# A change to a kernel

A Trainium2 kernel in raw Bass. Each change is traced through the code before it is run; then its result is given, and at the end why.

## The inputs

From the reference program:

~~~python
D_MODEL = 2048
BATCH = 1
SEQ = 256
DEPTH = 1
ATTN_WIDTH = D_MODEL // 2
CONV_WIDTH = D_MODEL - ATTN_WIDTH
D_MIX = ATTN_WIDTH + CONV_WIDTH
DIFF_HEAD_DIM = 64
N_DIFF_HEADS = ATTN_WIDTH // (2 * DIFF_HEAD_DIM)
CONV_KERNEL = 31
Q_BLOCK = 128
PEER_HEADS = 8
PEER_KEYS = 128
N_EXPERTS = PEER_KEYS * PEER_KEYS
PEER_TOPK = 16
PEER_KEY_DIM = 256
PEER_TOK_BLOCK = 64
EPS = 1e-6
IN_COLS = 3 * ATTN_WIDTH + 2 * CONV_WIDTH
kernel_name = "hybrid_diffattn_conformer_peer_block"
_drawn_inputs = setup_inputs
def setup_inputs(seed: int = 0) -> dict:
    key = jax.random.key(seed)
    ks = jax.random.split(key, 24)
    D = D_MODEL
    f32 = jnp.float32
    nrm = lambda k, shape, s: jax.random.normal(k, shape, f32) * s
    gain = lambda k, shape: 1.0 + nrm(k, shape, 0.05)
    return {
        "x": nrm(ks[0], (BATCH, SEQ, D), 1.0),
        "c": nrm(ks[1], (BATCH, D), 1.0),
        "w_ada": nrm(ks[2], (DEPTH, D, 6 * D), 0.2 * D ** -0.5),
        "b_ada": nrm(ks[3], (DEPTH, 6 * D), 0.01),
        "g_pre_mix": gain(ks[4], (DEPTH, D)),
        "g_post_mix": gain(ks[5], (DEPTH, D)),
        "g_pre_ffn": gain(ks[6], (DEPTH, D)),
        "g_post_ffn": gain(ks[7], (DEPTH, D)),
        "w_in": nrm(ks[8], (DEPTH, D, IN_COLS), D ** -0.5),
        "lambda_q1": nrm(ks[9], (DEPTH, DIFF_HEAD_DIM), 0.1),
        "lambda_k1": nrm(ks[10], (DEPTH, DIFF_HEAD_DIM), 0.1),
        "lambda_q2": nrm(ks[11], (DEPTH, DIFF_HEAD_DIM), 0.1),
        "lambda_k2": nrm(ks[12], (DEPTH, DIFF_HEAD_DIM), 0.1),
        "g_subln": gain(ks[13], (DEPTH, 2 * DIFF_HEAD_DIM)),
        "conv_w": nrm(ks[14], (DEPTH, CONV_KERNEL, CONV_WIDTH), CONV_KERNEL ** -0.5),
        "conv_b": nrm(ks[15], (DEPTH, CONV_WIDTH), 0.01),
        "conv_ln_g": gain(ks[16], (DEPTH, CONV_WIDTH)),
        "conv_ln_b": nrm(ks[17], (DEPTH, CONV_WIDTH), 0.01),
        "w_out": nrm(ks[18], (DEPTH, D_MIX, D), D_MIX ** -0.5),
        "peer_wq": nrm(ks[19], (DEPTH, D, PEER_HEADS * PEER_KEY_DIM), D ** -0.5),
        "peer_k1": nrm(ks[20], (DEPTH, PEER_KEYS, PEER_KEY_DIM // 2), (PEER_KEY_DIM // 2) ** -0.5),
        "peer_k2": nrm(ks[21], (DEPTH, PEER_KEYS, PEER_KEY_DIM // 2), (PEER_KEY_DIM // 2) ** -0.5),
        "peer_u": nrm(ks[22], (DEPTH, N_EXPERTS, D), D ** -0.5),
        "peer_v": nrm(ks[23], (DEPTH, N_EXPERTS, D), (PEER_HEADS * PEER_TOPK) ** -0.5),
    }
def setup_inputs(seed=0):
    import zlib
    import numpy as np
    out = dict(_drawn_inputs(seed))
    spreads = {}
    factors = {'g_pre_mix': 3.672,
     'g_post_mix': 4.355,
     'g_post_ffn': 8.0,
     'lambda_q1': 8.0,
     'lambda_k1': 8.0,
     'lambda_k2': 31.777,
     'g_subln': 5.113,
     'conv_b': 8.0,
     'conv_ln_g': 5.733,
     'conv_ln_b': 8.0,
     'lambda_q2': 2.778}
    for name, (base, spread) in spreads.items():
        noise = np.random.default_rng([zlib.crc32(name.encode()), seed]).standard_normal(out[name].shape)
        drawn = base * np.exp(spread * noise) if base else spread * noise
        out[name] = __import__('jax').numpy.asarray(drawn.astype(out[name].dtype))
    for name, factor in factors.items():
        out[name] = (out[name] * factor).astype(out[name].dtype)
    return out
~~~

## The kernel

This version passes the check below. Parts that the changes do not touch are left out, as marked.

~~~python
from contextlib import ExitStack
import math
import concourse.bass as bass
from concourse import mybir
P = 128
D = 2048
T = 256
TD = 192
TS = T - TD
SLICES = P // TS
KC = D // P
HEADS = 8
# ... lines 13 to 26 left out
UNIT = 1024
UCH = UNIT // P
BLOCKS = D // P
PAIRS = HEADS // 2
QK_BLOCKS = 4
SLOTS = 4
# ... lines 33 to 35 left out
class Phase:
    def __init__(self, before, n, per, plain=(), groups=()):
        self.n, self.per, self.plain, self.before, self.groups = n, per, plain, before, groups
        self.s = before.s_end if before else 0
        self.s_end = self.s + n * per
        self.block, self.blocks = self.s // 2, per // 2
# ... lines 42 to 53 left out
PH_MID = Phase(PH_UP, EXPERT_BLOCKS // 32, 16, plain=(7, 15), groups=(30, 31, 4, 11, 12, 13, 14, 15))
PH_THIRD = Phase(PH_MID, EXPERT_BLOCKS // 32, 16, groups=(5, 6, 7, 8, 9, 10, 16, 17))
PH_LAST = Phase(PH_THIRD, EXPERT_BLOCKS // 32, 16, groups=(0, 1, 2, 3, 18, 19, 20, 21))
PH_DOWN = Phase(PH_LAST, EXPERT_BLOCKS // 8, 16)
U_ORDER = [4 * g + i for ph in (PH_UP, PH_MID, PH_THIRD, PH_LAST) for i in range(4) for g in ph.groups]
assert sorted(U_ORDER) == list(range(EXPERT_BLOCKS))
N_A, N_W = 5 * KC, 2 * KC + 6 * PAIRS
W_QKV, W_OUT = KC, KC + 6 * PAIRS
A_GATE, A_FFN = 2 * KC, 3 * KC
MOD_ORDER = list(range(A_GATE))
for p in range(PAIRS):
    MOD_ORDER += [A_GATE + 4 * p, A_GATE + 4 * p + 1] + [A_FFN + p] * (p > 0)
    MOD_ORDER += [A_GATE + 4 * p + 2] + [A_FFN + p] * (p == 0) + [A_GATE + 4 * p + 3]
# ... lines 67 to 78 stand in the diff
MIX_FIRST, MIX_SECOND = (0, 1, 4, 5), (2, 3, 6, 7)
B_UP = PH_UP.block
B_END = B_UP + EXPERT_BLOCKS
GROUPS = EXPERT_BLOCKS // 4
ROWS = PEER_HEADS * TOPK // SLICES
TWO_ROWS, SIX_ROWS = (9, 11, 13, 15), (0, 1, 3, 4, 5, 6, 8, 9, 11, 12, 13, 14)
DOTS = {PH_MID: (TWO_ROWS, ()), PH_THIRD: (SIX_ROWS, SIX_ROWS), PH_LAST: (SIX_ROWS, SIX_ROWS)}
LATE_STEPS, LATE_AT = PH_DOWN.n - 2, 9
DOT_ROWS, DOT_STEPS, first, steps = {}, {}, 0, 0
for ph, (peeled, looped) in DOTS.items():
    DOT_ROWS[ph], DOT_STEPS[ph] = first, steps if peeled else steps - 1
    first += len(peeled) // 2 + (ph.n - 1) * len(looped) // 2
    steps += (len(peeled) > 0) + (ph.n - 1) * (len(looped) > 0)
# ... lines 92 to 119 left out
def build_block(nc, x, c, c_row, w_ada, w_gate_f, b_cols, g_cols, rows, w_front, lambdas, g_subln, conv_w,
                conv_vecs, peer_wq, peer_keys, peer_u, u_rows, peer_v, v_rows, out):
    with ExitStack() as ctx:
        def sb(name, shape, dt=F32):
            return ctx.enter_context(nc.sbuf_tensor(name, shape, dt))
        def sem(name):
            return ctx.enter_context(nc.semaphore(name))
        with nc.sbuf_tensor("to_mixed", [P, MIXED_AT], F32):
            with nc.sbuf_tensor("mixed_r", [P, 24 * T], F32R) as mixed_r:
                with nc.sbuf_tensor("to_y_high", [P, Y_HIGH_AT - MIXED_AT - 24 * T], F32):
                    with nc.sbuf_tensor("y_high_r", [P, MIX_UNITS * T], F32R) as y_high_r:
# ... lines 131 to 199 left out
        with nc.sbuf_tensor("raw", [P, RING, UNIT], F32) as raw:
            pass
        w_low = sb("w_low", [P, RING, UNIT], F32R)
        with nc.sbuf_tensor("early", [P, 5 * D], F32) as early:
            pass
        a2 = sb("a2", [P, KC * 2 * T], F32R)
        w_hi = sb("w_hi", [P, 2, UNIT], F32R)
# ... lines 207 to 211 left out
        w_slots = [early[:, n * D:(n + 1) * D] for n in range(4)]
# ... lines 213 to 215 left out
        highs = [w_hi[:, 0, :], w_hi[:, 1, :], a2[:, 3072 + 2 * D:3072 + 2 * D + UNIT]]
# ... lines 217 to 233 left out
        put_gate = sel[:, PUTS:2 * PUTS]
        with nc.sbuf_tensor("third_r", [P, D], F32R) as third_r:
            pass
        third = sb("third", [P, D])
        mix_highs = [w_hi[:, 0, :], w_hi[:, 1, :], third_r[:, 0:UNIT], third_r[:, UNIT:2 * UNIT]]
        y_high = y_high_r[:, :].rearrange("p (k t) -> p k t", t=T)
        def mixed_start(place):
            if 6 <= place < 14:
                return (place - 6) * T
            return (16 + (place if place < 6 else place - 8)) * T
        def mixed(place):
            return big[:, MIXED_AT + mixed_start(place):MIXED_AT + mixed_start(place) + T]
# ... lines 246 to 255 stand in the diff
        row_gate, row_ix = row_info[:, 0, :], row_info[:, 1, :].bitcast(U32)
        dots, row_act = sb("dots", [P, ROWS]), sb("row_act", [P, ROWS])
        dots_now = sb("dots_now", [P, len(SIX_ROWS) // 2, 2])
        pair = sel[:, 2 * PUTS:2 * PUTS + TD]
        low = sb("low", [P, TD], F32R)
        low_read = low[:, :].bitcast(F32)
        ident_r = sb("ident_r", [P, P], F32R)
        tiny = sb("tiny", [P, 32])
        lam_sum, lam_exp, neg_lam = tiny[:, 0:2], tiny[:, 2:4], tiny[:, 4:5]
        mx = [tiny[:, 8:12], tiny[:, 12:16]]
        sums = [tiny[:, 16:20], tiny[:, 20:24]]
        rcp = [tiny[:, 24:28], tiny[:, 28:32]]
# ... lines 268 to 273 left out
        mod_first = [sem(f"mod_first{j}") for j in range(SLOTS)]
        odd_landed = mod_first
        mod_in = [sem(f"mod_in{j}") for j in range(SLOTS)]
        w_in = [sem(f"w_in{j}") for j in range(SLOTS)]
        mod_used, w_used = sem("mod_used"), sem("w_used")
# ... lines 279 to 304 left out
        y_high_made, y_low_made, mix_high_made = z_ready, ln_n, silu_c
# ... lines 306 to 337 left out
        block = ctx.enter_context(nc.Block())
# ... lines 339 to 346 left out
        def mod_arrived(n):
            if n < A_GATE:
                return mod_first[n % SLOTS], 16 * (n // SLOTS + 1)
            return mod_in[n % SLOTS], 16 * ((n - A_GATE) // SLOTS + 1)
        def w_arrived(n):
            return w_in[n % SLOTS], 16 * (n // SLOTS + 1)
        def high_at(ph, j):
            return highs[HIGH_AT[j]] if ph is PH_DOWN else highs[ph.nth(j) % 2]
        def high_back(ph, j, i):
            return HIGH_BACK[j] if ph is PH_DOWN and (i is not None or j >= 2) else 2
        def late(i):
            return bass.ds(at(i, 1, EARLY_ROWS - 1), 1)
        @block.sync
        def _(sp):
            def bring(ph, i, w, block0=0, after=None):
                for n in range(ph.blocks):
                    block = ph.block + n
                    if block < RING // 2 and i is None:
                        sp.wait_ge(mod_used, N_RING - SLOTS + block + 1)
                    else:
                        sp.wait_ge(split_used, at(i, ph.per, 2 * block - RING + (1 if ph is PH_DOWN else 2)))
                    src = w[block0 + n] if i is None else \
                        w[bass.ds(i * ph.blocks + block0 + n, 1)].rearrange("o p n -> (o p) n")
                    if ph is PH_DOWN:
                        sp.dma_start(raw[:, 2 * block % RING, :], src[:, 0:UNIT]).then_inc(landed[block % 4], 16)
                        sp.wait_ge(split_used, at(i, ph.per, 2 * block - RING + 2))
                        sp.dma_start(raw[:, (2 * block + 1) % RING, :], src[:, UNIT:2 * UNIT])\
                            .then_inc(odd_landed[block % 4], 16)
                    else:
                        sp.dma_start(pairs[block % 4], src).then_inc(landed[block % 4], 16)
                    if after:
                        after(2 * n, i)
                        after(2 * n + 1, i)
            sp.dma_start(c_first, c_row.rearrange("(o d) -> o d", o=1)).then_inc(c_in, 16)
            for tt in range(2):
                sp.dma_start(x_tok[:, tt, :], x[tt]).then_inc(x_in, 16)
            def w_load(n):
                if n >= SLOTS:
                    sp.wait_ge(w_used, n - SLOTS + 1)
                sp.dma_start(w_slots[n % SLOTS], w_front[n]).then_inc(w_in[n % SLOTS], 16)
            for n in range(A_GATE):
                if n >= SLOTS:
                    sp.wait_ge(mod_used, n - SLOTS + 1)
                sp.dma_start(mod_slots[n % SLOTS], w_ada[n]).then_inc(mod_first[n % SLOTS], 16)
                if n % 2:
                    w_load(n // 2)
            def clear_weights(n):
                if n == 0:
                    sp.wait_ge(zeros_made, 1)
                dst = weights[:, n * 8 * TD:(n + 1) * 8 * TD].rearrange("p (a n) -> p a n", a=2)
                zeros = weights_in[0][:, :, :].rearrange("p a t -> p (a t)")
                sp.dma_start(dst, zeros[:, None, :].to_broadcast([P, 2, 4 * TD])).then_inc(weights_zero, 16)
# ... lines 399 to 402 left out
            def weights_group(g, i):
                src = weights[:, bass.ds(at(i, 8 * TD, 4 * TD * g), 4 * TD)]
                sp.dma_start(weights_in[g % 2][:, :, :].rearrange("p a t -> p (a t)"), src)\
                    .then_inc(weights_back[g % 2], 16)
            def weights_first(j, i):
                if j == 1:
                    sp.wait_ge(weights_put[0], 16 * PUTS_FIRST)
                    sp.wait_ge(weights_put[1], 16 * PUTS_SECOND)
                    sp.wait_ge(row_used, EARLY_ROWS)
                    weights_group(0, None)
                    weights_group(1, None)
                if j == 11:
                    sp.wait_ge(at_made, 1)
                    weights_group(2, None)
            def weights_next(j, i):
                if j in (3, 11):
                    g = 1 + j // 8
                    sp.wait_ge(at_made, at(i, 2, g - 1))
                    weights_group(g, i)
            def weights_last(j, i):
                if j == 3:
                    sp.wait_ge(at_made, GROUPS - 2)
                    weights_group(GROUPS - 1, None)
                if j == 7:
                    sp.wait_ge(at_lo, GROUPS - 3)
                    sp.dma_start(x_back.rearrange("p a b -> p (a b)"), x_saved).then_inc(x2_back, 16)
                    sp.dma_start(gate_f, gate_saved[0, :].partition_broadcast(P)).then_inc(gate_f_back, 16)
# ... lines 430 to 432 left out
            for ph, w, block0 in ((PH_UP, peer_u, 0), (PH_MID, peer_u, EXPERT_BLOCKS // 4),
                                  (PH_THIRD, peer_u, EXPERT_BLOCKS // 2), (PH_LAST, peer_u, 3 * EXPERT_BLOCKS // 4)):
                bring(ph, None, w, block0)
                with sp.Fori(1, ph.n) as i:
                    bring(ph, i, w, block0)
            bring(PH_DOWN, None, peer_v, 0, weights_first)
            with sp.Fori(1, PH_DOWN.n - 1) as i:
                bring(PH_DOWN, i, peer_v, 0, weights_next)
            bring(PH_DOWN, PH_DOWN.n - 1, peer_v, 0, weights_last)
            for n in range(4):
                tt, half = n // 2, slice((n % 2) * UNIT, (n % 2 + 1) * UNIT)
                sp.wait_ge(out_ready, n + 1)
                sp.dma_start(out[tt * P:(tt + 1) * P, half], ff_tok[:, tt, half]).then_inc(out_done, 16)
            sp.wait_ge(out_done, 64)
        @block.gpsimd
        def _(gp):
# ... lines 449 to 466 left out
            for tt in range(2):
                gp.iota(token[:, tt:tt + 1], pattern=[[0, 1]], base=tt * P, channel_multiplier=1,
                        allow_small_or_imprecise_dtypes=True).then_inc(zeros_made, 1)
            gp.wait_ge(c_spread, 4)
            gp.memset(acc_gate, 0.0).then_inc(pool, 1)
            gp.wait_ge(pool, 4)
            gp.dma_start(acc_gate[0:1, :], rows[0:1, :]).then_inc(bias_in, 16)
            for n in range(A_GATE, N_RING):
                gp.wait_ge(mod_used, max(A_GATE, n - SLOTS + 1))
                gp.dma_start(mod_slots[n % SLOTS], w_ada[n]).then_inc(mod_in[n % SLOTS], 16)
            gp.wait_ge(y_ready, PAIRS)
            gp.memset(acc_last, 0.0).then_inc(pool, 1)
# ... lines 479 to 485 stand in the diff
                gp.dma_start(gate_in_ring[:, d % 2, :], w_ada[N_RING + d]).then_inc(gate_f_in[d % 2], 16)
            for g in range(KC):
                if g < 2:
                    gp.wait_ge(late_mod_used, LATE_MODS + DEFERRED + g - 1)
                else:
                    gp.wait_ge(ada_used, 2 * (g - 1))
                gp.dma_start(gate_in_ring[:, g % 2, :], w_gate_f[g]).then_inc(gate_f_in[g % 2], 16)
            def gather(n, table, where, done):
                gp.indirect_dma_start(where, None, table, bass.IndirectOffsetOnAxis(ap=row_ix[:, n:n + 1], axis=0))\
                    .then_inc(done, 16)
            def put_weights(n):
                tt, h, k = PUT_ORDER[n]
# ... lines 498 to 545 left out
        @block.scalar
        def _(act):
# ... lines 548 to 569 left out
            for b in range(8):
                act.wait_ge(xn_ready, b + 1)
                act.activation(hT[:, 2 * b:2 * b + 2, :].rearrange("p a b -> p (a b)"), ps[:, b, :], ACT.Copy)\
# ... lines 573 to 578 left out
            for ch in range(CONV_CHUNKS):
                if ch < 6:
                    act.wait_ge(glu_done, ch // 2 + 1)
                else:
                    act.wait_ge(w_used, KC)
                act.activation(sig[:, ch, :], ps[:, 4 + ch // 2, (ch % 2) * T:(ch % 2 + 1) * T], ACT.Sigmoid)\
                    .then_inc(sig_ready, 1)
            def put_qk(p, j):
                e = QK_BLOCKS * p + j
                act.wait_ge(w_used, W_QKV + 6 * p + j + 1)
                if p >= 2:
                    act.wait_ge(s_ready, 2 * p - 2)
                act.activation(qk[:, QK_BLOCKS * (p % 2) + j, :], ps[:, e % 2, 0:T], ACT.Copy).then_inc(qk_evac, 1)
            def put_v(p):
                act.wait_ge(w_used, W_QKV + 6 * p + 6)
                if p >= 2:
                    act.wait_ge(o_ready, 2 * p - 2)
                act.activation(v_tok[:, p % 2, :, :].rearrange("p a b -> p (a b)"), ps[:, 4, :], ACT.Copy)\
                    .then_inc(v_evac, 1)
            def exps(h):
                act.wait_ge(neg_max, h + 1)
                for m in range(2):
                    for qb, (a, b) in enumerate(((0, 128), (128, 384))):
# ... lines 602 to 605 left out
            def put_aT(h):
# ... lines 607 to 609 left out
                act.activation(aT[:, h % 2, :], ps[:, 6, 0:384], ACT.Copy).then_inc(aT_copied, 1)
# ... lines 611 to 619 left out
            def head_norm(p):
# ... lines 621 to 623 left out
                for col in range(4):
                    done = act.activation(o_n[:, col // 2, (col % 2) * P:(col % 2 + 1) * P],
                                          ps[:, 7, col * P:(col + 1) * P], ACT.Copy, scale=o_st[:, col:col + 1])
                done.then_inc(on_ready, 1)
            def put_y(p):
                act.wait_ge(oT_ready, p + 1)
                act.activation(yT[:, 2 * p:2 * p + 2, :].rearrange("p a b -> p (a b)"), ps[:, 6, :], ACT.Copy,
# ... lines 631 to 653 left out
            exps(HEADS - 1)
            put_aT(HEADS - 2)
            act.wait_ge(ln_cent, 1)
            act.activation(conv_sq, convT, ACT.Square).then_inc(ln_sq, 1)
            head_squares(HEADS - 2)
            put_aT(HEADS - 1)
            act.wait_ge(ln_var, 1)
            act.activation(stat[:, 1, :], stat[:, 1, :], ACT.Sqrt).then_inc(ln_root, 1)
            for ch in range(CONV_CHUNKS):
                act.wait_ge(ln_n, 1 + ch // 4)
                act.activation(convT[:, ch, :], convT[:, ch, :], ACT.Silu, bias=conv_v[:, 2, ch:ch + 1],
                               scale=conv_v[:, 1, ch:ch + 1]).then_inc(z_ready, 1)
# ... lines 666 to 690 stand in the diff
                act.activation(mix_junk[:, n * 512:(n + 1) * 512], ps[:, (MIX_FIRST, MIX_SECOND)[half][n], :], ACT.Square,
                               accum_out=m_ss[:, n // 2, col:col + 1]).then_inc(mix_sq, 1)
            def mix_squares_first():
                act.wait_ge(w_used, W_OUT + 8)
                for k, n in enumerate((2, 3, 0, 1)):
                    if k >= 2:
                        act.wait_ge(mix_gated, k - 1)
                    mix_square(0, n)
            def mix_squares_tile(tt):
                act.wait_ge(mix_sq, 4 + 2 * tt)
                if tt:
                    act.wait_ge(w_used, N_W)
# ... lines 703 to 711 left out
            def hi(ph, j, i):
# ... lines 713 to 717 left out
                elif ph is PH_DOWN:
                    act.wait_ge(odd_landed[s // 2 % 4], at(i, 16 * ph.blocks // 4, 16 * ((s - ph.s) // 8 + 1 + A_GATE // SLOTS)))
# ... lines 720 to 723 left out
                act.activation(high_at(ph, j), raw[:, s % RING, :], ACT.Copy).then_inc(hi_ready, 1)
# ... lines 725 to 736 left out
            def x2_squares(n):
# ... lines 738 to 741 left out
                act.activation(mix_junk[:, (n % 2) * UNIT:(n % 2 + 1) * UNIT], x_tok[:, n // 2, (n % 2) * UNIT:(n % 2 + 1) * UNIT], ACT.Square,
# ... lines 743 to 751 left out
            act.wait_ge(mod_used, N_RING)
# ... lines 753 to 763 left out
            act.wait_ge(w_used, N_W)
            def high_chunk(k):
                act.wait_ge(turned, k + 1)
                if k == K_RING:
                    act.wait_ge(late_mod_used, LATE_MODS + DEFERRED)
# ... lines 769 to 773 left out
                act.activation(a_hi[:, k, :], h_full[:, k, :], ACT.Copy).then_inc(h_hi, 1)
# ... lines 775 to 781 left out
            def put_q(blk):
                bank = (MIX_SECOND + MIX_FIRST)[blk // 2]
                act.activation(qT[:, blk, :], ps[:, bank, (blk % 2) * T:(blk % 2 + 1) * T], ACT.Copy)\
                    .then_inc(gemm_evac, 1)
            def copy_scores(k):
                act.wait_ge(sc_ready, k + 1)
                act.activation(s_all[:, 2 * k:2 * k + 2, :],
                               ps[:, MIX_SECOND[k % 4], :].rearrange("p (a b) -> p a b", a=2), ACT.Copy)\
                    .then_inc(sc_copied, 1)
            act.activation(ident_r[:, :], ident[:, :], ACT.Copy).then_inc(ident_put, 1)
# ... lines 792 to 806 left out
            def put_low(b0, i, per):
                act.wait_ge(split_used, at(i, 2 * per, 2 * b0 + 2))
                act.activation(low[:, :], ps[:, b0 % 2, TD:2 * TD], ACT.Copy).then_inc(low_put, 1)
            def gelu(ph, n, i):
                act.wait_ge(summed, at(i, ph.blocks, ph.block + n - B_UP + 1))
                place = strip_of(ph, n, i)
                strip = routed_v[:, bass.ds(place, 1), :].rearrange("p o t -> p (o t)")
                act.activation(strip, strip if by_vector(ph, n, i) else ps[:, (ph.block + n) % 2, 0:TD], ACT.Gelu)\
# ... lines 815 to 841 left out
            def up_unit(ph, j, i, first=False):
                hi(ph, j, i)
                m, per = j // 2, ph.blocks
                if j % 2 and not (first and m == 0):
                    put_low(ph.block + m - 1, i, per)
# ... lines 847 to 850 left out
            for j in range(PH_UP.per):
# ... lines 852 to 858 left out
                if j == 6:
                    for n in range(2):
                        act.activation(h_twice[:, :, n * TS:(n + 1) * TS], h_full[:, :, TD:T], ACT.Copy)\
# ... lines 862 to 865 left out
                if j == 14:
                    for g in range(4):
                        act.wait_ge(h_turned, g + 1)
                        act.activation(h_tok[:, g * 512:(g + 1) * 512], ps[:, 4 + g, :], ACT.Copy)\
# ... lines 870 to 896 left out
            def high_group(g, i, made):
                act.wait_ge(at_made, made)
                b = 4 * (g % 2)
                act.activation(a_down[:, b:b + 4, P:P + TD], routed_v[:, bass.ds(at(i, 8, 4 * g), 4), :], ACT.Copy)\
# ... lines 901 to 924 left out
            def put_pairs(b):
                act.wait_ge(split_used, PH_DOWN.s_end - 1 + b // 6)
                act.activation(f_second[:, (b - 4) * 512:(b - 3) * 512], ps[:, b, :], ACT.Copy).then_inc(f_put_act, 1)
# ... lines 928 to 950 left out
        @block.tensor
        def _(pe):
            def add_low(b, i, per):
                pe.wait_ge(low_put, at(i, per, b - B_UP + 1))
                pe.matmul(ps[:, b % 2, 0:TD], ident_r[:, :], low[:, :], start=False, stop=True,
                          skip_group_check=True).then_inc(summed, 1)
            def product(ph, n, i, ahead=None):
                b = ph.block + n
# ... lines 959 to 962 left out
                for half in range(2):
# ... lines 964 to 968 left out
                    if j in ph.plain:
                        for k in range(UCH):
                            kc = half * UCH + k
                            done = pe.matmul(ps[:, b % 2, 0:TD], raw[:, s % RING, k * P:(k + 1) * P],
                                             h_full[:, kc, 0:TD], start=False, stop=False, skip_group_check=True)
# ... lines 974 to 976 left out
                    for k in range(UCH):
                        kc = half * UCH + k
                        done = pe.matmul(ps[:, b % 2, 0:2 * TD].rearrange("p (m t) -> p m t", m=2),
                                         high_at(ph, j)[:, k * P:(k + 1) * P], a_pair[:, kc, :, 0:TD], start=kc == 0,
                                         stop=False, skip_group_check=True)
                    done.then_inc(hi_used, 1)
                    pe.wait_ge(lo_ready, ph.count(j, i))
                    for k in range(UCH):
                        kc = half * UCH + k
                        done = pe.matmul(ps[:, b % 2, 0:TD], w_low[:, s % RING, k * P:(k + 1) * P], a_hi[:, kc, 0:TD],
                                         start=False, stop=False, skip_group_check=True)
# ... lines 988 to 1003 left out
            for k in range(KC):
                n = k
                pe.wait_ge(*w_arrived(n))
                pe.wait_ge(h_made_first, k + 1)
                for ch in range(CONV_CHUNKS):
                    for b in (ch, 8 + ch):
                        done = pe.matmul(ps[:, b // 2, (b % 2) * T:(b % 2 + 1) * T],
                                         w_slots[n % SLOTS][:, b * P:(b + 1) * P], hT[:, k, :],
                                         start=k == 0 and b % 2 == 0, stop=k == KC - 1, skip_group_check=True)
                    if k == KC - 1 and ch in (1, 3, 5):
                        done.then_inc(glu_done, 1)
                done.then_inc(w_used, 1)
            def qk_block(p, j):
# ... lines 1017 to 1021 left out
                pe.wait_ge(*w_arrived(n))
                for kc in range(KC):
                    done = pe.matmul(ps[:, e % 2, 0:T], w_slots[n % SLOTS][:, kc * P:(kc + 1) * P], hT[:, kc, :],
                                     start=kc == 0, stop=kc == KC - 1)
                done.then_inc(w_used, 1)
            def v_half(p, half):
                n = W_QKV + 6 * p + 4 + half
                pe.wait_ge(*w_arrived(n))
                for k in range(KC // 2):
                    kc = half * (KC // 2) + k
                    for tt in range(2):
                        done = pe.matmul(ps[:, 4, tt * T:(tt + 1) * T], hT[:, kc, tt * P:(tt + 1) * P],
                                         w_slots[n % SLOTS][:, k * T:(k + 1) * T],
                                         start=kc == 0 and tt == 0, stop=kc == KC - 1, skip_group_check=True)
                done.then_inc(w_used, 1)
# ... lines 1037 to 1098 left out
            def keep_going(place, times):
                for _ in range(times):
                    pe.matmul(place, ident[:, :], ones[:, :], start=True, stop=True, skip_group_check=True)
# ... lines 1102 to 1106 left out
            def mix_step(half, j, banks=range(4)):
                n = W_OUT + 8 * half + j
                pe.wait_ge(*w_arrived(n))
                for k in range(2):
                    place = 2 * j + k
                    if 6 <= place < 14:
                        pe.wait_ge(z_ready, place - 5)
                    else:
                        pe.wait_ge(y_ready, j + 1 if j < 3 else PAIRS)
                    for bank in banks:
                        tt, cols = bank // 2, k * UNIT + (bank % 2) * 512
                        done = pe.matmul(ps[:, (MIX_FIRST, MIX_SECOND)[half][bank], :],
                                         mixed(place)[:, tt * P:(tt + 1) * P], w_slots[n % SLOTS][:, cols:cols + 512],
                                         start=place == 0, stop=place == KC - 1, skip_group_check=True)
                if 3 in banks:
                    done.then_inc(w_used, 1)
                elif j == 7:
                    done.then_inc(mix_first, 1)
            def mix_split(j):
                for m in (2 * j, 2 * j + 1):
# ... lines 1127 to 1137 stand in the diff
                        for c in range(2):
                            done = pe.matmul(ps[:, MIX_SECOND[2 * tt + c], :], y_high[:, m, tt * P:(tt + 1) * P],
                                             mix_low_at(m)[:, c * 512:(c + 1) * 512], start=False, stop=False,
                                             skip_group_check=True)
                done.then_inc(w_used, 1)
            pe.wait_ge(qk_evac, QK_BLOCKS * PAIRS)
            pe.wait_ge(v_evac, PAIRS)
            mix_step(0, 0)
            turn_probs(HEADS - 2)
            pe.wait_ge(s_read, HEADS)
            over_channels(0)
            mix_step(0, 1)
            values(HEADS - 2)
            turn_probs(HEADS - 1)
            over_channels(1)
            mix_step(0, 2)
            values(HEADS - 1)
            mix_step(0, 3)
            mix_step(0, 4)
            turn_heads(PAIRS - 1)
            mix_step(0, 5)
            mix_step(0, 6)
            pe.wait_ge(mod_used, MOD_GATES)
            pe.wait_ge(ln_var, 1)
            pe.wait_ge(y_ready, PAIRS)
            for g in range(4):
                done = pe.matmul(ps[:, MIX_SECOND[g], :], ones[:, :], acc_gate[:, g * 512:(g + 1) * 512],
                                 start=True, stop=True)
# ... lines 1166 to 1171 stand in the diff
                mix_step(1, j, (0, 1))
            for j in range(5, 8):
                mix_step(1, j, (2, 3))
            def turned_chunk(k):
                return ps[:, MIX_FIRST[k % 4], 0:T]
            def turn_x2(k, tt):
                return pe.matmul(turned_chunk(k)[:, tt * P:(tt + 1) * P], x_tok[:, tt, k * P:(k + 1) * P],
                                 diag[:, tt, :], start=True, stop=True)
            def query_blocks(u):
                k, banks = u % KC, (MIX_SECOND, MIX_FIRST)[u // KC]
                def part(blk, w, a, m):
                    return pe.matmul(ps[:, banks[blk // 2], (blk % 2) * T:(blk % 2 + 1) * T],
                                     w[:, blk * P:(blk + 1) * P], a[:, k, :],
                                     start=u == KC and m == 0 and blk % 2 == 0, stop=k == KC - 1 and m == 2,
                                     skip_group_check=True)
# ... lines 1187 to 1198 left out
            def plain_query(k, tt, blocks):
                for blk in blocks:
                    cols = slice((blk % 2) * T + tt * P, (blk % 2) * T + (tt + 1) * P)
                    done = pe.matmul(ps[:, MIX_SECOND[blk // 2], cols], raw[:, k, blk * P:(blk + 1) * P],
                                     h_full[:, k, tt * P:(tt + 1) * P], start=k == 0 and tt == 0 and blk % 2 == 0,
                                     stop=False, skip_group_check=True)
# ... lines 1205 to 1280 left out
            def down(i):
                for j in range(PH_DOWN.per):
# ... lines 1283 to 1286 left out
                    first, low, second = (a_down[:, blk, P:2 * P], a_down[:, blk, 0:P], a_down[:, blk, 2 * P:3 * P])
                    high, lower = high_at(PH_DOWN, j), w_low[:, j % RING]
                    for m, (tt, a, w) in enumerate(((0, first, high), (0, low, high), (1, second, high),
# ... lines 1290 to 1293 left out
                        for n in range(2):
                            done = pe.matmul(ps[:, 4 * tt + 2 * (j % 2) + n, :], a, w[:, n * 512:(n + 1) * 512],
                                             start=i is None and blk == 0 and m in (0, 2), stop=False,
                                             skip_group_check=True)
# ... lines 1298 to 1305 left out
            for g in range(4):
# ... lines 1307 to 1311 left out
                pe.matmul(ps[:, 4 + g, :], pair[:, 0:P], acc[:, cols], start=True, stop=False, skip_group_check=True)
                pe.matmul(ps[:, 4 + g, :], pair[:, TS:TD], f_second[:, cols], start=False, stop=True,
                          skip_group_check=True).then_inc(f_paired, 1)
        @block.vector
        def _(dve):
# ... lines 1317 to 1323 left out
            def lo(ph, j, i):
                s = ph.s + j
                if j not in ph.plain:
                    dve.wait_ge(hi_ready, ph.count(j, i))
                    dve.tensor_tensor(w_low[:, s % RING, :], raw[:, s % RING, :], high_at(ph, j).bitcast(F32),
                                      ALU.subtract).then_inc(lo_ready, 1)
# ... lines 1330 to 1333 left out
            def sum_block(ph, n, i):
                dve.wait_ge(low_put, at(i, ph.blocks, ph.block + n - B_UP + 1))
                dve.tensor_tensor(routed_v[:, bass.ds(strip_of(ph, n, i), 1), :].rearrange("p o t -> p (o t)"),
                                  ps[:, (ph.block + n) % 2, 0:TD], low_read, ALU.add).then_inc(summed, 1)
            def dots_at(ph, j, i):
# ... lines 1339 to 1344 left out
                buf, cols, steps = ROW_BUF[row + n], slice(half * UNIT, (half + 1) * UNIT), DOT_STEPS[ph]
# ... lines 1346 to 1365 left out
            def gate_f_step(n):
                g, half = n // 2, slice((n % 2) * UNIT, (n % 2 + 1) * UNIT)
                dve.wait_ge(gate_f_in[g % 2], 16 * ((DEFERRED + g) // 2 + 1))
                if n < 2:
                    dve.wait_ge(last_bias_in, 16)
                else:
                    dve.wait_ge(ada_used, n - 1)
                dve.scalar_tensor_tensor(acc_last[:, half], gate_in_ring[:, g % 2, half], cT[:, g:g + 1],
                                         acc_last[:, half], ALU.mult, ALU.add).then_inc(ada_used, 1)
            def column_sum(nth):
                n, group, k = MOD_AT[nth], (nth // A_FFN) * 2 + nth % 2, (nth % A_FFN) // 2
                dve.wait_ge(*mod_arrived(n))
                dve.tensor_tensor_reduce(mod_slots[n % SLOTS], mod_slots[n % SLOTS], c_all, 1.0, 0.0, ALU.mult, ALU.add,
                                         macc[:, group, k:k + 1]).then_inc(mod_used, 1)
            def late_column_sum(d):
                nth = MOD_ORDER[N_RING + d]
                group, k = (nth // A_FFN) * 2 + nth % 2, (nth % A_FFN) // 2
# ... lines 1383 to 1395 stand in the diff
            def gate_step(k):
                n = MOD_AT[A_GATE + k]
                dve.wait_ge(*mod_arrived(n))
                if k == 0:
                    dve.wait_ge(bias_in, 16)
                else:
                    dve.wait_ge(mod_used, n)
                dve.scalar_tensor_tensor(acc_gate, mod_slots[n % SLOTS], cT[:, k:k + 1], acc_gate, ALU.mult, ALU.add)\
                    .then_inc(mod_used, 1)
            def column_sums(a, b):
                for nth in range(a, b):
                    column_sum(A_FFN + nth)
            dve.wait_ge(x_sq, 2)
# ... lines 1409 to 1416 left out
            for k in range(KC):
# ... lines 1418 to 1429 left out
                dve.wait_ge(mod_used, 2 * k + 1)
                dve.tensor_scalar(modc[:, 0, k:k + 1], macc[:, 0, k:k + 1], b_col[:, 0, k:k + 1], None, ALU.add)
                dve.wait_ge(mod_used, 2 * k + 2)
# ... lines 1433 to 1445 left out
            def head_scores(h):
# ... lines 1447 to 1452 left out
                for m in range(2):
                    dve.wait_ge(s_read_m[m], h + 1)
                    for qb, (a, b) in enumerate(((0, 128), (128, 384))):
# ... lines 1456 to 1459 left out
            def head_combine(h):
# ... lines 1461 to 1464 left out
                for qb, (a, b) in enumerate(((0, 128), (128, 384))):
                    done = dve.tensor_scalar(p[:, 1, a:b], p[:, 1, a:b], r[:, 2 + qb:3 + qb], None, ALU.mult)
                link(done)
                for qb, (a, b) in enumerate(((0, 128), (128, 384))):
# ... lines 1469 to 1491 left out
            column_sums(0, 1)
# ... lines 1493 to 1495 left out
            link(dve.tensor_tensor(neg_lam, lam_exp[:, 1:2], lam_exp[:, 0:1], ALU.subtract))
            link(dve.tensor_scalar(neg_lam, neg_lam, -LAMBDA_INIT, None, ALU.add))
            for p in range(1, PAIRS):
# ... lines 1499 to 1506 left out
                column_sums(p, p + 1)
# ... lines 1508 to 1519 left out
            column_sums(4, 5)
# ... lines 1521 to 1524 left out
            dve.tensor_tensor(convT, convT, bcast_t(stat[:, 0, :], 8), ALU.subtract).then_inc(ln_cent, 1)
            head_combine(HEADS - 1)
            dve.wait_ge(ln_sq, 1)
            sum_channels(conv_sq)
            column_sums(5, 6)
            dve.wait_ge(ln_sum, 2)
            dve.tensor_scalar(stat[:, 1, :], ps[:, 3, 0:T], 1.0 / (P * CONV_CHUNKS), EPS, ALU.mult, ALU.add)\
                .then_inc(ln_var, 1)
            dve.wait_ge(ln_root, 1)
            link(dve.reciprocal(stat[:, 1, :], stat[:, 1, :]))
            dve.wait_ge(ln_cent, 1)
            for half in range(2):
                chans = convT[:, 4 * half:4 * half + 4, :]
                dve.tensor_tensor(chans, chans, bcast_t(stat[:, 1, :], 4), ALU.mult).then_inc(ln_n, 1)
            column_sums(6, 9)
# ... lines 1540 to 1561 stand in the diff
                dve.tensor_tensor(mg[:, n // 2, cols], ps[:, (MIX_FIRST, MIX_SECOND)[half][n], :], gate_row[:, cols],
                                  ALU.mult).then_inc(mix_gated, 1)
            dve.wait_ge(w_used, W_OUT + 8)
            for n in range(4):
# ... lines 1566 to 1572 stand in the diff
                else:
                    dve.wait_ge(mix_first, 1)
                gate_mix(1, 2 * tt)
                dve.wait_ge(mix_sq, 4 + 2 * tt + 1)
                gate_mix(1, 2 * tt + 1)
            def mod_columns(ks, used, n):
                dve.wait_ge(used, n)
                dve.tensor_tensor(modc[:, 2, ks], macc[:, 2, ks], b_col[:, 2, ks], ALU.add)
                link(dve.tensor_tensor(modc[:, 3, ks], macc[:, 3, ks], b_col[:, 3, ks], ALU.add))
                dve.tensor_tensor(modc[:, 3, ks], modc[:, 3, ks], g_col[:, 1, ks], ALU.mult).then_inc(mod_f, 1)
            def wq_lo(u):
                if u < PH_WQ.s:
                    lo(PH_Q0, u, None)
# ... lines 1586 to 1596 left out
            def residual(n):
                tt, half = n // 2, slice((n % 2) * UNIT, (n % 2 + 1) * UNIT)
                dve.scalar_tensor_tensor(x_tok[:, tt, half], mg[:, tt, half], m_st[:, tt:tt + 1],
                                         x_tok[:, tt, half], ALU.mult, ALU.add).then_inc(x2_ready, 1)
            def x2_variance(tt):
                dve.wait_ge(x2_sq, 2 * tt + 2)
                link(dve.tensor_tensor(x2_st[:, tt:tt + 1], x2_ss[:, tt, 0:1], x2_ss[:, tt, 1:2], ALU.add))
                variance(x2_st[:, tt:tt + 1], x2_var)
            def x2_diagonal(tt):
                dve.wait_ge(x2_root, tt + 1)
                link(dve.reciprocal(x2_st[:, tt:tt + 1], x2_st[:, tt:tt + 1]))
                dve.tensor_scalar(diag[:, tt, :], ident[:, :], x2_st[:, tt:tt + 1], None, ALU.mult)\
                    .then_inc(x2_diag, 1)
            gate_tile(0)
# ... lines 1611 to 1617 stand in the diff
            gate_tile(1)
            mix_scale(1)
            residual(2)
            residual(3)
            x2_variance(1)
            x2_diagonal(1)
            def low_chunk(k):
                dve.wait_ge(h_put, k + 1)
                dve.wait_ge(h_hi, k + 1)
                dve.tensor_tensor(a_lo[:, k, :], h_full[:, k, :], a_hi[:, k, :].bitcast(F32), ALU.subtract)\
                    .then_inc(h_ready, 1)
            for k in range(FIRST_PLAIN):
                low_chunk(k)
            for u in range(FIRST_PLAIN, KC):
                wq_lo(u)
                low_chunk(u)
                if u < FIRST_PLAIN + DEFERRED:
                    late_column_sum(u - FIRST_PLAIN)
                else:
                    gate_f_step(u - FIRST_PLAIN - DEFERRED)
                if u == FIRST_PLAIN + DEFERRED:
                    mod_columns(slice(K_RING, KC), late_mod_used, LATE_MODS + DEFERRED)
            gate_n = KC - FIRST_PLAIN - DEFERRED
            for u in range(KC, 2 * KC):
                wq_lo(u)
                for _ in range(2 if u in TWO_GATE_STEPS else 1):
                    gate_f_step(gate_n)
                    gate_n += 1
            def experts(ph, q, i, base, row0):
# ... lines 1647 to 1701 left out
                dve.tensor_scalar(gates[:, bass.ds(r, 1), :].rearrange("p o n -> p (o n)"), top16, top16[:, 0:1],
                                  None, ALU.subtract).then_inc(gate_in, 1)
# ... lines 1704 to 1769 left out
            def low_group(g, i):
# ... lines 1771 to 1773 left out
                dve.tensor_tensor(a_down[:, b:b + 4, 0:P], routed_v[:, blocks, 0:P],
                                  a_down[:, b:b + 4, P:2 * P].bitcast(F32), ALU.subtract)
                dve.tensor_tensor(a_down[:, b:b + 4, P + TD:2 * TD], routed_v[:, blocks, P:TD],
                                  a_down[:, b:b + 4, 2 * P:P + TD].bitcast(F32), ALU.subtract).then_inc(at_lo, 1)
# ... lines 1778 to 1803 left out
            def add_row(m, i, four):
                n, half, cols = m // 2, m % 2, slice((m % 2) * UNIT, (m % 2 + 1) * UNIT)
# ... lines 1806 to 1857 left out
            def finish_tile(tt):
# ... lines 1859 to 1861 left out
                for n in range(2):
                    half = slice(n * UNIT, (n + 1) * UNIT)
# ... lines 1864 to 1874 left out
def kernel(x, c, w_ada, b_ada, g_pre_mix, g_post_mix, g_pre_ffn, g_post_ffn, w_in, lambda_q1, lambda_k1,
# ... lines 1876 to 1896 left out
    order = [0, 1, 2, 3, 4, 5] + [8 + k for k in range(CONV_CHUNKS)] + [6, 7]
    mix = np.asarray(w_out)[0].reshape(KC, P, 2, UNIT)[order]
    mix = mix.reshape(KC // 2, 2, P, 2, UNIT).transpose(3, 0, 2, 1, 4).reshape(KC, P, D)
    wq = np.asarray(peer_wq[0]).reshape(KC // 2, 2, P, 2, UNIT).transpose(3, 0, 2, 1, 4).reshape(KC, P, D)
# ... lines 1901 to 1932 left out
~~~

## The check

Each version is built for the chip and then run in the instruction-level simulator with its race detector on. The run must end, and the outputs must be finite and agree with the reference within bounds. A version can fail by a data race, a semaphore race, a deadlock, NaN or inf, wrong values, a read of memory that it has not written, or a refusal by the build. The simulator fills memory that was never written with NaN and refuses most reads of bytes that still belong to an earlier tile.

## Change 1, to the kernel above

~~~diff
--- before.py
+++ after.py
@@ -67,12 +67,13 @@
 MOD_GATES = len(MOD_ORDER)
 MOD_ORDER += range(A_FFN + PAIRS, N_A)
 MOD_AT = {nth: n for n, nth in enumerate(MOD_ORDER)}
-DEFERRED = 4
+DEFERRED = 2
 N_RING = N_A - DEFERRED
 K_RING = KC - DEFERRED // 2
-SPLIT_STEPS = 5
+SPLIT_FROM, SPLIT_STEPS = 2, 3
 MIX_UNITS = 2 * SPLIT_STEPS
-TWO_GATE_STEPS = (18, 22, 26, 30)
+TWO_GATE_STEPS = (20, 28)
+SUMS_AHEAD = 2 * KC - DEFERRED - 3
 MIXED_AT, Y_HIGH_AT = 12528, 20736
 Y_HIGHS, Y_LOWS, MIX_HIGHS = CONV_CHUNKS, 2, 5
 HIGHS_USED, MIX_LOWS, LATE_MODS = 4, TAPS * CONV_CHUNKS, CONV_CHUNKS
@@ -246,10 +247,10 @@
         def mixed_low(place):
             return mixed_r[:, mixed_start(place):mixed_start(place) + T]
         def mix_low_at(m):
-            start = (W_OUT + 8 + m // 2) % SLOTS * D + m % 2 * UNIT
+            start = (W_OUT + 8 + SPLIT_FROM + m // 2) % SLOTS * D + m % 2 * UNIT
             return a2[:, start:start + UNIT]
         def mix_raw_at(m):
-            return w_slots[(W_OUT + 8 + m // 2) % SLOTS][:, m % 2 * UNIT:(m % 2 + 1) * UNIT]
+            return w_slots[(W_OUT + 8 + SPLIT_FROM + m // 2) % SLOTS][:, m % 2 * UNIT:(m % 2 + 1) * UNIT]
         weights_in = [third[:, n * 4 * TD:(n + 1) * 4 * TD].rearrange("p (a t) -> p a t", t=TD) for n in range(2)]
         token = sb("token", [P, 2])
         row_info = sb("row_info", [P, 2, ROWS])
@@ -479,7 +480,7 @@
             gp.wait_ge(pool, 5)
             gp.dma_start(acc_last[0:1, :], rows[1:2, :]).then_inc(last_bias_in, 16)
             gp.wait_ge(mod_used, N_RING)
-            gp.wait_ge(w_used, W_OUT + 8 + SPLIT_STEPS)
+            gp.wait_ge(w_used, W_OUT + 8 + SPLIT_FROM + SPLIT_STEPS)
             for d in range(DEFERRED):
                 if d >= 2:
                     gp.wait_ge(late_mod_used, LATE_MODS + d - 1)
@@ -666,25 +667,24 @@
             head_squares(HEADS - 1)
             head_norm(PAIRS - 1)
             put_y(PAIRS - 1)
-            def put_y_high(place):
+            def put_y_high(m):
+                place = 2 * SPLIT_FROM + m
                 if place < 6:
                     act.wait_ge(y_ready, PAIRS)
                 else:
                     act.wait_ge(z_ready, place - 5)
-                act.activation(y_high[:, place, :], mixed(place), ACT.Copy).then_inc(y_high_made, 1)
+                act.activation(y_high[:, m, :], mixed(place), ACT.Copy).then_inc(y_high_made, 1)
             def mix_high(m):
-                act.wait_ge(*w_arrived(W_OUT + 8 + m // 2))
+                act.wait_ge(*w_arrived(W_OUT + 8 + SPLIT_FROM + m // 2))
                 if m >= 4:
                     act.wait_ge(mix_high_used, HIGHS_USED + m - 3)
                     act.wait_ge(mix_low_made, MIX_LOWS + m - 3)
                 act.activation(mix_highs[m % 4], mix_raw_at(m), ACT.Copy).then_inc(mix_high_made, 1)
-            for place in range(MIX_UNITS):
-                put_y_high(place)
-            for m in range(4):
-                mix_high(m)
+            for m in range(MIX_UNITS):
+                put_y_high(m)
             act.wait_ge(gate_made, 4)
             act.dma_start(g_row, rows[3, :].partition_broadcast(P)).then_inc(g_row_in, 16)
-            for m in range(4, MIX_UNITS):
+            for m in range(MIX_UNITS):
                 mix_high(m)
             def mix_square(half, n):
                 col = 2 * half + n % 2
@@ -1127,11 +1127,11 @@
                     pe.wait_ge(y_low_made, Y_LOWS + m + 1)
                     pe.wait_ge(mix_high_made, MIX_HIGHS + m + 1)
                     for tt in range(2):
-                        for low, a in enumerate((y_high[:, m, :], mixed_low(m))):
+                        for a in (y_high[:, m, :], mixed_low(2 * SPLIT_FROM + m)):
                             for c in range(2):
                                 done = pe.matmul(ps[:, MIX_SECOND[2 * tt + c], :], a[:, tt * P:(tt + 1) * P],
                                                  mix_highs[m % 4][:, c * 512:(c + 1) * 512],
-                                                 start=m == 0 and not low, stop=False, skip_group_check=True)
+                                                 start=False, stop=False, skip_group_check=True)
                     done.then_inc(mix_high_used, 1)
                     pe.wait_ge(mix_low_made, MIX_LOWS + m + 1)
                     for tt in range(2):
@@ -1166,6 +1166,8 @@
             done.then_inc(gate_sum_ready, 1)
             mix_step(0, 7)
             pe.wait_ge(gate_made, 4)
+            for j in range(SPLIT_FROM):
+                mix_step(1, j)
             for j in range(SPLIT_STEPS):
                 mix_split(j)
             for j in range(5, 8):
@@ -1383,13 +1385,14 @@
                 dve.wait_ge(gate_f_in[d % 2], 16 * (d // 2 + 1))
                 dve.tensor_tensor_reduce(gate_in_ring[:, d % 2, :], gate_in_ring[:, d % 2, :], c_all, 1.0, 0.0, ALU.mult,
                                          ALU.add, macc[:, group, k:k + 1]).then_inc(late_mod_used, 1)
-            def y_low(place):
-                dve.wait_ge(y_high_made, Y_HIGHS + place + 1)
+            def y_low(m):
+                place = 2 * SPLIT_FROM + m
+                dve.wait_ge(y_high_made, Y_HIGHS + m + 1)
                 dve.wait_ge(w_used, W_OUT + place // 2 + 1)
-                dve.tensor_tensor(mixed_low(place), mixed(place), y_high[:, place, :].bitcast(F32), ALU.subtract)\
+                dve.tensor_tensor(mixed_low(place), mixed(place), y_high[:, m, :].bitcast(F32), ALU.subtract)\
                     .then_inc(y_low_made, 1)
             def mix_low(m):
-                dve.wait_ge(*w_arrived(W_OUT + 8 + m // 2))
+                dve.wait_ge(*w_arrived(W_OUT + 8 + SPLIT_FROM + m // 2))
                 dve.wait_ge(mix_high_made, MIX_HIGHS + m + 1)
                 dve.tensor_tensor(mix_low_at(m), mix_raw_at(m), mix_highs[m % 4].bitcast(F32), ALU.subtract)\
                     .then_inc(mix_low_made, 1)
@@ -1540,22 +1543,21 @@
             heads_variance(PAIRS - 1)
             column_sums(9, 10)
             heads_scale(PAIRS - 1)
-            column_sums(10, 13)
-            for place in range(MIX_UNITS):
-                y_low(place)
-            mix_low(0)
-            mix_low(1)
-            column_sums(13, 14)
+            column_sums(10, 15)
             dve.wait_ge(gate_sum_ready, 1)
             dve.wait_ge(g_row_in, 16)
             for g in range(4):
                 cols = slice(g * 512, (g + 1) * 512)
                 dve.tensor_tensor(gate_row[:, cols], ps[:, MIX_SECOND[g], :], g_row[:, cols], ALU.mult)\
                     .then_inc(gate_made, 1)
-            for m in range(2, MIX_UNITS):
+            column_sums(15, 17)
+            for m in range(MIX_UNITS):
+                y_low(m)
+            column_sums(17, 18)
+            for m in range(MIX_UNITS):
                 mix_low(m)
                 if m % 2:
-                    column_sums(14 + m // 2 - 1, 14 + m // 2)
+                    column_sums(18 + m // 2, 19 + m // 2)
             dve.wait_ge(gate_made, 4)
             def gate_mix(half, n):
                 cols = slice(half * UNIT + n % 2 * 512, half * UNIT + (n % 2 + 1) * 512)
@@ -1566,7 +1568,7 @@
                 if n >= 2:
                     dve.wait_ge(mix_sq, n - 1)
                 gate_mix(0, n)
-            column_sums(13 + SPLIT_STEPS, 2 * KC - DEFERRED - 1)
+            column_sums(18 + SPLIT_STEPS, SUMS_AHEAD)
             def gate_tile(tt):
                 if tt:
                     dve.wait_ge(w_used, N_W)
@@ -1611,7 +1613,7 @@
             mix_scale(0)
             residual(0)
             residual(1)
-            column_sums(2 * KC - DEFERRED - 1, 2 * KC - DEFERRED)
+            column_sums(SUMS_AHEAD, 2 * KC - DEFERRED)
             x2_variance(0)
             x2_diagonal(0)
             mod_columns(slice(0, K_RING), mod_used, N_RING)
~~~

### Trace

1. The diff in order.
   - Constants: `DEFERRED` 4→2, so `N_RING` 76→78 and `K_RING` 14→15. `SPLIT_FROM, SPLIT_STEPS = 2, 3`, `MIX_UNITS` 10→6, `TWO_GATE_STEPS = (20, 28)`, `SUMS_AHEAD` = 27.
   - `mix_low_at`, `mix_raw_at`: slot index shifted by `SPLIT_FROM`.
   - gpsimd: the `w_used` wait before the deferred loads.
   - scalar: `put_y_high(m)` reads place 4+m; all `mix_high` calls move behind `gate_made` and the `g_row` DMA.
   - tensor: `mixed_low(4+m)`, `start=False` in the splits, and `mix_step(1, 0)`, `mix_step(1, 1)` added.
   - vector: `y_low`, `mix_low` shifted and moved; column sums redistributed, three left until after `residual(1)`.

2. Coverage of the second half. `mix_step(1, 0..1)` takes n=48, 49 (places 0–3), the splits take n=50, 51, 52 (places 4–9), and j=5..7 take n=53..55 (places 10–15). All 16 places occur once. `mix_step(1, 0)` uses all four `MIX_SECOND` banks with `start=place == 0`, so each bank's bits are cleared by its first matmul. The splits then rightly use `start=False`. The PE waits `gate_made` ≥ 4 first, so the vector reads of the gate sums in those banks are over.

3. In-place lows. `mixed_r` lies over `mixed`, so `mixed_low(place)` overwrites its own source. First trip m=0: place 4, waits `y_high_made` ≥ 9 and `w_used` ≥ 40+2+1 = 43, so `mix_step(0, 2)` is done. Last trip m=5: place 9, waits 14 and 45. Places 0–3 are read raw by `mix_step(1, 0..1)` and nothing overwrites them. `y_high` is indexed 0..5 in a tensor of 6·256 columns, which fits.

4. Weight slots. n=50 goes to slot 2 and is loaded once `w_used` ≥ 47, which frees n=46. n=52 goes to slot 0 at `w_used` ≥ 49, freeing n=48. `mix_low_at(4)` gives (40+8+2+2)%4 = 0, the same slot as `mix_raw_at(4)`. `mix_low` waits for `mix_high_made` before overwriting. `w_arrived(52)` is `w_in[0]` ≥ 16·14, which matches the load count.

5. Could the moved scalar work deadlock? `gate_made` = 4 needs `gate_sum_ready`, which needs `mod_used` ≥ 52, `ln_var` and `y_ready`. None needs a `mix_high`. The vector reaches the gate products before any `y_low`. `mix_high(4)` needs `mix_high_used` ≥ 5 and `mix_low_made` ≥ base+1, from m=0, which need no later `mix_high`. No cycle.

6. Column sums. nth runs 10–14, 15–16, 17, then 18, 19, 20 at m=1, 3, 5, then `column_sums(21, 27)`, then `column_sums(27, 30)`. They are contiguous. With n = 48+nth, the last is n=77, so `mod_used` reaches 78. k reaches 14, matching `slice(0, K_RING)` with 15 columns. Deferred 78 and 79 both give k=15.

7. Deferred ring. gpsimd waits `w_used` ≥ 40+8+2+3 = 53, the same number as before and equal to the end of the last split. d=0, 1 fill both buffers. Gate g=0 waits `late_mod_used` ≥ 8+2+0−1 = 9, and g=1 waits 10. Vector g=0 waits 16·((2+0)//2+1) = 32 on `gate_f_in[0]`: one deferred plus one gate load. Gate steps change by +2 in the first loop and −2 in the second, so the total is kept.

8. `N_RING` has another user that the diff leaves alone: in `bring`, `sp.wait_ge(mod_used, N_RING - SLOTS + block + 1)`, before `sp.dma_start(pairs[block % 4], src)`. Which ring load does this wait release?
   - Before: block 0 waits 73, so n=72 has been read, slot 72%4 = 0. Block 3 waits 76, n=75, slot 3. Block b is released by the last user of slot b.
   - After: block 0 waits 75, so n=74 has been read, slot 2. Block 1 waits 76, n=75, slot 3. Blocks 2 and 3 wait 77 and 78, n=76 and 77, slots 0 and 1.

   The last users of slots 0 and 1 are now n=76 and n=77, read only when `mod_used` reaches 77 and 78. If `pairs[b]` is the memory of `mod_slots[b]`, block 0 is released two sums too early.

9. Does the code tie `pairs[b]` to `mod_slots[b]`? The definitions are in left-out lines. The printed wait itself makes the first raw blocks depend on mod slots, so the rings share memory. `raw` as four pairs of D words matches four mod slots of D words. With `N_RING` = 76 the release matches b to b in the passing code. A definition rotated by `N_RING` would absorb the change, and none is printed.

10. Timing under the plain mapping. gpsimd issues n=76 into slot 0 after `mod_used` ≥ 73. The vector reaches `mod_used` = 75 at the end of `column_sums(21, 27)`. It then runs `gate_tile(0)`, `mix_scale(0)` and two residuals before reading n=75, 76, 77. SP's last weight load waits `w_used` ≥ 52, which `mix_split(1)` supplies, so SP is free and its block 0 DMA goes out in that interval. Nothing orders that write against the n=76 DMA write or against `column_sum`'s read and write of the slot. The Trainium skill states that nothing orders DMAs across the engines and that only a full completion count does. Block 1 against n=77 in slot 1 is the same case.

11. Weighing. The split shift, PSUM start flags, weight slots and counts all close. The unclosed place is the handover from mod ring to raw ring, since 78 is not a multiple of `SLOTS`. Under the straightforward layout a data race is met on every schedule and precedes any comparison of values. The remaining doubt is the unprinted definition of `mod_slots`. The forecast is a data race on raw pair 0.

Verdict before the run: it fails with a data race (chance of passing: 36 in 100).

### Result

The version failed with a data race.

~~~text
RaceCondition: Single-core race (core 0)
WRITE(raw) without proper synchronization with prior op WRITE(raw) that updates mod_in0 to 192, but this WRITE only waited on mod_in0 >= 176. Both are SDMA packets (numbered per (queue, engine) ring, over the whole run, in the order their producers registered them): prior is packets on SWDGE queue 0 (qPoolDynamic) engines 0,1,2,3,4,5,6,7,8,9,10,11,12,13,14,15 (#45 on engine 0); current is packets on HWDGE queue of SP (qSPDynamicHW) engines 0,1,2,3,4,5,6,7,8,9,10,11,12,13,14,15 (#107 on engine 0): different DMA queues, and nothing but a waited semaphore orders packets across queues. Remedy: wai [cut]
Prior Instruction I-1069 :  PL DMACopy wait:S[mod_used]>=73 out=[dt.float32@raw_set:[[8192, 128], [1, 2048]]] in=[dt.float32@in_w_ada_set+19922944:[[2048, 128], [1, 2048]]] queue=qPoolDynamic mode=Copy oob_is_err=True cce_op=AluOpType.bypass single_packet=False ant_dge_precooked=False  update:S[mod_in0]+=16
Current Instruction I-241 :  SP DMACopy wait:S[mod_used]>=75 out=[dt.float32@raw_set:[[8192, 128], [1, 2048]]] in=[dt.float32@in_peer_wq_set:[[2048, 128], [1, 2048]]] queue=qSPDynamicHW mode=Copy oob_is_err=True cce_op=AluOpType.bypass single_packet=False ant_dge_precooked=True  update:S[landed0]+=16
~~~

## Trying a fix

Steps 8 and 10 found this: I-1069 is the load of n=76 into slot 0 (`mod_in0` to 192), and I-241 overwrites it after only `mod_used` >= 75. Each of the four blocks must wait for the last `n` below `N_RING` congruent to it modulo `SLOTS`; `DEFERRED` can stay 2.

~~~diff
--- before.py
+++ after.py
@@ -364,5 +364,5 @@
                     block = ph.block + n
                     if block < RING // 2 and i is None:
-                        sp.wait_ge(mod_used, N_RING - SLOTS + block + 1)
+                        sp.wait_ge(mod_used, N_RING - (N_RING - 1 - block) % SLOTS)
                     else:
                         sp.wait_ge(split_used, at(i, ph.per, 2 * block - RING + (1 if ph is PH_DOWN else 2)))
~~~

Blocks 0 to 3 now wait for 77, 78, 75 and 76, one past the last ring load of slots 0 to 3, whose arrival `column_sum` awaited. With `N_RING` = 76 the formula gives the old 73 to 76. The sums that reach 78 need no raw block in the printed order, so a deadlock is unlikely. The main risk is a hidden second fault in the left-out query steps or in the memory under `gate_in_ring`. Chance of passing: 85 in 100.

The patched version passed the check.

The run confirms the forecast: the race is gone and no second fault showed; the patched version was not run on a chip. The patch cures the fault and keeps the whole change. Block 0 gives up the overlap with the last slot 0 load and with the vector's work up to the column sum that reads it; the overlap with that load was the race. That blocks 1 to 3 share memory with slots 1 to 3 rests on left-out definitions. No other printed place needs mending.

## Why change 1 failed

The rule that decides the case is that a slot passes to a new ring only after its own last user in the old ring. `N_RING - SLOTS + block` names that user only when `N_RING` is a multiple of `SLOTS`. The kernel before the change was protected by 76, which is such a multiple; 78 is not.

A chip is exposed too (not run): the Trainium skill says, in its page on DMA, that DMAs from different issuing engines are not ordered without a completion wait. By the code, `column_sum` of n=76 could also read expert-query weights, or write its products over them.

The trace in hindsight. The forecast of a data race on raw pair 0 was right. Step 8 decided it, with "block 0 waits 75" while slot 0's last load is n=76; step 10 named the write against the n=76 DMA. Recounted: 78−4+0+1 = 75, (76−32)//4+1 = 12 and 16·12 = 192, (72−32)//4+1 = 11 and 16·11 = 176. Step 9 rested on left-out definitions of `pairs` and `mod_slots`; the message settles it for slot 0, since both DMAs write `raw_set` at the same offset. Step 3's overlay of `mixed_r` on `mixed` also rests on left-out lines. The patched version keeps block 1 from the same fault, likely under that layout, by waiting for 78.

To carry over. When a change alters the length of a load sequence that shares ring slots with a later one, recompute for each slot the last user's index and compare it with the handover wait, especially if the length stops being a multiple of the slot count.
